# A change to a kernel

A Trainium2 kernel in raw Bass. Each change is traced through the code before it is run; then its result is given, and at the end why.

## The inputs

From the reference program:

~~~python
D_MODEL = 1024
BATCH = 1
SEQ = 256
DEPTH = 2
N_MIXERS = 2
DN_HEADS = 8
DN_HEAD_DIM = 128
DN_DIM = DN_HEADS * DN_HEAD_DIM
DN_CONV = 4
DN_CHUNK = 64
DN_IN = 4 * DN_DIM + 2 * DN_HEADS
MB_HEADS = 8
MB_HEAD_DIM = D_MODEL // MB_HEADS
MB_DIM = MB_HEADS * MB_HEAD_DIM
MB_BLOCK = 256
MB_TOPK = 3
MB_QCHUNK = 16
D_FF = 4 * D_MODEL
RMS_EPS = 1e-6
N_DN_LAYERS = (DEPTH + 1) // 2
N_MB_LAYERS = DEPTH // 2
DEPTH_2 = 1
CHUNK = 64
Q_BLOCK = 128
MEM_LEN = 256
HEAD_DIM = 64
BR_W = 512
N_BRANCH = 4
A_HEADS = BR_W // (2 * HEAD_DIM)
F_HEADS = BR_W // HEAD_DIM
CONV_W = BR_W
CONV_K = 31
SC_W = BR_W
SC_K = 3
IN_COLS = 3 * BR_W + (3 * BR_W + F_HEADS) + 2 * CONV_W + 3 * SC_W
X_HEADS = 4
X_HEAD_DIM = 128
X_W = X_HEADS * X_HEAD_DIM
D_FF_2 = 2816
FFN_K = 3
EPS = 1e-6
_drawn_inputs = setup_inputs
def setup_inputs(seed=0):
    out = dict(first_inputs(seed))
    for name, value in second_inputs(seed + 1).items():
        if name != "x":
            out[name + "_2"] = value
    return out
def setup_inputs(seed=0):
    import zlib
    import numpy as np
    out = dict(_drawn_inputs(seed))
    spreads = {}
    factors = {'dn_out_norm_g': 3.51,
     'b_fgt_2': 33.992,
     'lam_q1_2': 7.963,
     'lam_k1_2': 5.698,
     'lam_k2_2': 5.034,
     'diff_norm_2': 2.888,
     'b_glu_2': 8.0,
     'conv_dw_b_2': 4.078,
     'conv_ln_g_2': 2.929,
     'conv_ln_b_2': 8.0,
     'b_gate_2': 8.0,
     'ffn_dw_b_2': 3.634,
     'mlp_norm_g': 2.805}
    for name, (base, spread) in spreads.items():
        noise = np.random.default_rng([zlib.crc32(name.encode()), seed]).standard_normal(out[name].shape)
        drawn = base * np.exp(spread * noise) if base else spread * noise
        out[name] = __import__('jax').numpy.asarray(drawn.astype(out[name].dtype))
    for name, factor in factors.items():
        out[name] = (out[name] * factor).astype(out[name].dtype)
    return out
~~~

## The kernel

This version passes the check below. Parts that the changes do not touch are left out, as marked.

~~~python
from contextlib import ExitStack
import concourse.bass as bass
from concourse import mybir
F32 = mybir.dt.float32
F32R = mybir.dt.float32r
I32 = mybir.dt.int32
ALU = mybir.AluOpType
ACT = mybir.ActivationFunctionType
AX = mybir.AxisListType.X
P = 128
T = 256
NT = T // P
D = 1024
KT = D // P
RING = 4
RAW = 2
AHEAD = 3
UNIT = 2048
# ... lines 19 to 21 left out
    def __init__(self, sem, value, step=0):
        self.sem, self.value, self.step = sem, value, step
        self.done = (sem, value)
    def at(self, i):
        return self.value + self.step * i if self.step else self.value
class Signal:
    def __init__(self, sem):
        self.sem, self.count = sem, 0
    def next(self):
        self.count += 1
        return Mark(self.sem, self.count)
    def many(self, n):
        return [self.next() for _ in range(n)]
    def loop(self, iterations, n):
        out = [Mark(self.sem, self.count + k + 1, n) for k in range(n)]
        self.count += n * iterations
        return out
class Use:
    def __init__(self, bank, n, step=0):
        self.bank, self.n, self.step, self.ps = bank, n, step, bank.ps
        self.filled, self.freed = bank.filled, bank.freed
        self.done = (bank.freed, n + 1)
# ... lines 44 to 47 left out
        self.ps, self.filled, self.freed, self.count = ps, filled, freed, 0
# ... lines 49 to 57 left out
        self.sem, self.n = sem, 0
# ... lines 59 to 71 left out
    def __init__(self, U, use=None, dst=None, tokens=False, scale=1.0, uses=None):
        self.U, self.use, self.dst, self.tokens, self.scale, self.uses = U, use, dst, tokens, scale, uses
class Norm:
    def __init__(self, act_tile, dve_before, dve_after, pool_tile, g, pe=None, act_parts=None, dve_parts=None,
                 parts=None, ready=None, pe_tile=None, act_part=None, dve_part=None, dve_half=None, hi=None):
        self.act_tile, self.dve_before, self.dve_after = act_tile, dve_before, dve_after
# ... lines 78 to 81 left out
        self.hi = hi
# ... lines 83 to 88 left out
        self.max, self.normalise, self.scaled, self.y_lo = max, normalise, scaled, y_lo
        self.root = root
def build(nc, A, out):
    ctx = ExitStack()
    with ctx:
        def sb(name, shape, dt=F32, c=ctx):
            return c.enter_context(nc.sbuf_tensor(name, shape, dt))
        def sem(name):
            return ctx.enter_context(nc.semaphore(name))
        raw = sb("raw", [P, RAW, UNIT])
        whi = sb("whi", [P, RING, UNIT], F32R)
        wlo = sb("wlo", [P, RING, UNIT], F32R)
# ... lines 101 to 104 left out
        hid_flat = [sb(n_, [P, 4 * T + 32], F32R) for n_ in ("hhi", "hlo")]
        hhi, hlo = (b_[:, at_:at_ + 4 * T].rearrange("p (a b t) -> p a b t", a=2, b=2)
# ... lines 107 to 132 left out
        for b in range(8):
            ps = ctx.enter_context(nc.psum_tensor(f"bank{b}", [P, 512], F32))
            banks.append(Bank(ps, sem(f"filled{b}"), sem(f"freed{b}")))
        G, O = banks[:4], banks[4:]
        raw_in = [sem(f"raw_in{s}") for s in range(RAW)]
        hi_ready, lo_ready, unit_begun = sem("hi_ready"), sem("lo_ready"), sem("unit_begun")
# ... lines 139 to 143 left out
        hid_sq = Signal(sem("hid_sq"))
# ... lines 145 to 147 left out
        hid_lo = Signal(sem("hid_lo"))
# ... lines 149 to 164 left out
        def f32(ap):
            return ap.bitcast(F32)
# ... lines 167 to 190 left out
        def load(sp, U, src, n=0, i=0):
            s = U % RAW
            if U >= RAW:
                sp.wait_ge(lo_ready, at_unit(U - RAW + 1, n, i))
# ... lines 195 to 198 left out
        def split_hi(act, U, n=0, i=0):
            V = U + AHEAD
            if not n and V >= total_units:
                return
            s = V % RING
            r = V % RAW
            act.wait_ge(raw_in[r], 16 * (V // RAW + 1) + (16 * (n // RAW) * i if n else 0))
            if V >= RING:
                act.wait_ge(unit_begun, at_unit(V - RING + 2, n, i))
            nc.scalar.activation(whi[:, s, :], raw[:, r, :], ACT.Copy).then_inc(hi_ready, 1)
        def split_lo(dve, U, n=0, i=0):
            V = U + AHEAD
            if not n and V >= total_units:
                return
            s = V % RING
# ... lines 214 to 219 stand in the diff
            for half, arrived in ((0, first_in), (1, raw_in[0])):
                sp.dma_start(raw[:, 0, FIRST[half]].rearrange("p (k n) -> p k n", k=KT // 2),
                             src[:, 4 * half:4 * half + 4, :]).then_inc(arrived, 16)
        def first_split_hi(act, half):
            act.wait_ge(raw_in[0] if half else first_in, 16)
            nc.scalar.activation(whi[:, 0, FIRST[half]], raw[:, 0, FIRST[half]], ACT.Copy)\
                .then_inc(hi_ready if half else first_hi.sem, 1)
        def first_split_lo(dve, half):
            if half:
                dve.wait_ge(hi_ready, 1)
            else:
                dve.wait_ge(first_hi.sem, first_hi.value)
            nc.vector.tensor_tensor(wlo[:, 0, FIRST[half]], raw[:, 0, FIRST[half]], f32(whi[:, 0, FIRST[half]]),
                                    ALU.subtract).then_inc(lo_ready if half else first_lo.sem, 1)
        def first_product(pe, use, norm):
            wh, wl = wview(whi, 0, KT), wview(wlo, 0, KT)
            pe.wait_ge(use.freed, use.n)
            for half in range(2):
                tiles = [(f, k) for f in range(2) for k in range(4 * half, 4 * half + 4)]
                for q in (half, 2 + half):
                    pe.wait_ge(norm.hi[q].sem, norm.hi[q].value)
                if half:
                    pe.wait_ge(hi_ready, 1)
# ... lines 243 to 250 left out
                if half:
                    pe.wait_ge(lo_ready, 1)
# ... lines 253 to 279 left out
        def narrow_copy(act, use, n):
            act.wait_ge(use.filled, use.n + 1)
            nc.scalar.activation(head_rows[0:n, 0:T], use.ps[0:n, 0:T], ACT.Copy).then_inc(use.freed, 1)
# ... lines 283 to 291 left out
        def after_norm_product(pe, use, wh, wl, ahi, alo, norm):
            def product(f, k, w, x, start=False, stop=False):
                return pe.matmul(use.ps[:, f * T:(f + 1) * T], w[:, k, f * P:(f + 1) * P], x[:, k, :], start=start,
                                 stop=stop, skip_group_check=True)
            for half in range(2):
                tiles = [(f, k) for f in range(2) for k in range(4 * half, 4 * half + 4)]
                for q in (half, 2 + half):
                    pe.wait_ge(norm.hi[q].sem, norm.hi[q].value)
# ... lines 300 to 309 left out
        def gemm_features(pe, U, use, ahi, alo, n=0, i=0, kts=KT, wk0=0, begins=True, norm=None):
            s = U % RING
            pe.wait_ge(lo_ready, at_unit(U + 1, n, i))
# ... lines 313 to 326 left out
        def wide_features(pe, U, uses, n=0, i=0, norm=None, between=None):
            s = U % RING
            pe.wait_ge(lo_ready, at_unit(U + 1, n, i))
# ... lines 330 to 336 left out
            if norm:
                for half in range(2):
                    for q in (half, 2 + half):
                        pe.wait_ge(norm.hi[q].sem, norm.hi[q].value)
# ... lines 341 to 368 left out
        def copy_low(act, dst, uses, copied, i=0, f=None):
# ... lines 370 to 378 left out
        def add_low(dve, dst, uses, copied, i=0, f=None):
            for f in range(2) if f is None else [f]:
                part = dst[:, f * T:(f + 1) * T]
                dve.wait_ge(copied[f].sem, copied[f].at(i))
                nc.vector.tensor_tensor(part, uses[f].ps[:, 0:T], part, ALU.add).then_inc(uses[f].freed, 1)
        def features_part(pe, U, use, ahi, alo, first, last):
            s = U % RING
            if first == 0:
                pe.wait_ge(lo_ready, U + 1)
# ... lines 388 to 397 left out
        def tile_product(pe, U, tok, norm, t):
            s = U % RING
            if t == 0:
                pe.wait_ge(lo_ready, U + 1)
# ... lines 402 to 405 left out
            for half in range(2):
                pe.wait_ge(norm.hi[2 * t + half].sem, norm.hi[2 * t + half].value)
# ... lines 408 to 413 left out
            for half in range(2):
                part = norm.parts[2 * t + half]
# ... lines 416 to 442 left out
        def gemm_tokens(pe, U, use, ahi, alo, between=None):
# ... lines 444 to 457 left out
        def gemm_rows(pe, U, uses, ahi, alo, first=False, last=False, n=0, i=0):
# ... lines 459 to 475 left out
        def gemm_rows_by_tile(pe, Us, uses, operands, ready, first=False, between=None, late=None):
            for t in range(NT):
                ts = slice(t * P, (t + 1) * P)
                for n, U in enumerate(Us):
# ... lines 480 to 486 left out
                    for k in range(2):
                        if late and t == 0 and n == len(Us) - 1:
                            pe.wait_ge(late[k].sem, late[k].value)
                        for c in range(2):
# ... lines 491 to 493 left out
                            done = n == len(Us) - 1 and k == 1
# ... lines 495 to 567 left out
        def load_gain(pool, g, units=0):
# ... lines 569 to 601 left out
        def transposed_norm(src, g_ap, src_ready, dst_hi, dst_lo, spread=None):
# ... lines 603 to 607 left out
            hi = x_hi.many(4)
# ... lines 609 to 622 left out
            def dve_after(dve, t):
                for k in range(2):
                    dve_half(dve, t, k)
# ... lines 626 to 638 left out
            def part(dst, q):
# ... lines 640 to 670 left out
        def add_normed_rows(uses, g_ap):
# ... lines 672 to 681 left out
            def dve_before(dve, t):
                gain_loaded(dve, g)
                for k in range(2):
                    use, squared = uses[2 * t + k], r.ss[2 * t + k]
                    if k:
                        dve_mean_square(dve, r, t)
                    dve.wait_ge(squared.sem, squared.value)
                    nc.vector.tensor_tensor(norm_x[:, t, HALF[k]], use.ps[:, :], gain_buf(g)[:, HALF[k]], ALU.mult)\
                        .then_inc(use.freed, 1)
            def dve_after(dve, t):
                for use in uses[2 * t:2 * t + 2]:
                    dve.wait_ge(use.freed, use.n + 1)
                dve.wait_ge(r.rs[t].sem, r.rs[t].value)
                for k in range(2):
                    nc.vector.scalar_tensor_tensor(h[:, t, HALF[k]], norm_x[:, t, HALF[k]],
                                                   nrs[:, r.c + t:r.c + t + 1], h[:, t, HALF[k]],
                                                   ALU.mult, ALU.add).then_inc(marks[2 * t + k].sem, 1)
            return Norm(act_tile, dve_before, dve_after, lambda pool, t: pool_root(pool, r, t), g,
                        ready=lambda t, k: marks[2 * t + k].done)
        def norm_in_place(src_ready, g_ap):
# ... lines 702 to 709 left out
            def dve_after(dve, t):
                dve.wait_ge(r.rs[t].sem, r.rs[t].value)
                gain_loaded(dve, g)
                for k in range(2):
                    nc.vector.scalar_tensor_tensor(h[:, t, HALF[k]], h[:, t, HALF[k]],
                                                   nrs[:, r.c + t:r.c + t + 1], gain_buf(g)[:, HALF[k]],
                                                   ALU.mult, ALU.mult).then_inc(marks[2 * t + k].sem, 1)
# ... lines 717 to 729 left out
        def dve_tiles(dve, *chain):
            for t in range(NT):
                dve_tile_of(dve, t, *chain)
# ... lines 733 to 744 left out
        def dve_hand_over(dve, add, norm, last, kv=None):
# ... lines 746 to 797 left out
        def mlp(up, down, norm):
# ... lines 799 to 818 left out
            def act_a(act, U, p_, uses, hi_, re_, copied, n=0, i=0):
# ... lines 820 to 823 left out
                nc.scalar.activation(hid_r[:, p_, :], hid_r[:, p_, :], ACT.Relu).then_inc(re_.sem, 1)
# ... lines 825 to 838 left out
            def pe_f(pe):
# ... lines 840 to 843 left out
                with pe.Fori(0, loop) as i:
                    wide_features(pe, L[0], ul[0], 4, i)
                    pe.wait_ge(hid_lo.sem, lo_s[1].value + 2 * i)
# ... lines 847 to 851 left out
                pe.wait_ge(hid_lo.sem, lo_s[1].value + 2 * loop)
# ... lines 853 to 919 left out
        def deltanet_in(norm):
            W = A["dn_w_in"][0]
            units = [unit(features(W, 256 * u)) for u in range(12)]
# ... lines 923 to 928 left out
            first_tap, silus = a2d.many(12), Signal(sem("dn_silu")).many(12)
            squares = Signal(sem("dn_square")).many(8)
            al, e1, e2, l1 = Signal(sem("dn_scalar_act")).many(4)
            z_d, u_d, g_d = Signal(sem("dn_scalar_dve")).many(3)
            roots = dict(zip((1, 0), Signal(sem("dn_root")).many(2)))
            gates_spread = Signal(sem("dn_gates_spread")).many(4)
# ... lines 935 to 945 left out
            def act_square_sums(act, x):
                act.wait_ge(uss[x].filled, uss[x].n + 1)
                nc.scalar.activation(sum_rows[x], uss[x].ps[:, :], ACT.Copy).then_inc(uss[x].freed, 1)
# ... lines 949 to 955 left out
            def pe_in(pe):
                for u in range(12):
                    if u == 0:
                        first_product(pe, uses[0], norm)
# ... lines 960 to 968 stand in the diff
                        pe_square_sums(pe, 1)
                        pe.wait_ge(tables_built, 1)
                        pe.wait_ge(g_d.sem, g_d.value)
# ... lines 972 to 984 left out
            def act_square(act, u):
                act.wait_ge(silus[u].sem, silus[u].value)
                s2 = slice(2 * u, 2 * u + 2)
# ... lines 988 to 998 stand in the diff
                    for f in range(2):
                        ft = 2 * u + f
                        ins = nc.scalar.activation(qkv[:, ft, :], uses[u].ps[:, f * T:(f + 1) * T], ACT.Copy,
# ... lines 1002 to 1059 left out
            def dve_square_means(dve, x):
                dve.wait_ge(ust[x].filled, ust[x].n + 1)
                turned = ust[x].ps[:, :].rearrange("p (j t c r) -> p j t c r", j=2, t=NT, c=4)
                heads = msn[:, 16 * x:16 * x + 16].rearrange("p (t c j) -> p j t c", t=NT, c=4)
# ... lines 1064 to 1096 left out
        def deltanet_chains(proj):
# ... lines 1098 to 1118 left out
            moved, cleared = Signal(sem("dn_block_moved")).many(4), Signal(sem("dn_block_cleared")).many(4)
            blocks_turned = Signal(sem("dn_blocks_turned"))
            turned = [blocks_turned.many(4) for s in range(5)]
            nbk_d = Signal(sem("dn_nbk")).next()
            egc_a, kl_a = Signal(sem("dn_decay")).many(2)
            kdec_d = Signal(sem("dn_decay_dve")).next()
            rq_d = Signal(sem("dn_query_roots")).next()
            keys_spread = Signal(sem("dn_keys_spread")).many(4)
            keys_staged, keys_hi = (Signal(sem(n_)).next() for n_ in ("dn_keys_staged", "dn_keys_hi"))
            ident_in = Signal(sem("dn_ident_in")).many(4)
            b_done = Signal(sem("dn_b_done")).many(4)
            z_silu = Signal(sem("dn_z_silu")).next()
            o_ss, o_ms, o_rt = (Signal(sem(n_)).many(2) for n_ in ("dn_o_squares", "dn_o_means", "dn_o_roots"))
            on_d = [Signal(sem(f"dn_on{g}")).many(2) for g in range(2)]
            y_hi, y_lo = ([Signal(sem(f"dn_y_{w}{g}")).many(2) for g in range(2)] for w in ("hi", "lo"))
            q_d = Signal(sem("dn_qs")).many(2)
# ... lines 1135 to 1324 left out
            def act_key_rows(act):
                act.wait_ge(uT.filled, uT.n + 1)
                nc.scalar.activation(row_parts[:, 0:P], uT.ps[:, 0:P], ACT.Copy).then_inc(keys_hi.sem, 1)
            def act_ident(act, c):
                act.wait_ge(uG[c].freed, uG[c].n + 1)
                nc.scalar.activation(xt[c][:, :, 0:64], bc3(block_ident, 4), ACT.Copy).then_inc(ident_in[c].sem, 1)
            def act_turned(act, c, use):
                act.wait_ge(use.filled, use.n + 1)
                nc.scalar.activation(flat(xi_[c]), use.ps[:, 0:256], ACT.Copy).then_inc(use.freed, 1)
# ... lines 1334 to 1356 left out
            def act_levels(act):
                for s in range(6):
                    for c in range(4):
# ... lines 1360 to 1362 left out
                        nc.scalar.activation(flat(yb_[c])[rows], use.ps[rows, 0:256], ACT.Copy).then_inc(use.freed, 1)
# ... lines 1364 to 1375 left out
            def act_copy(act, dst, use):
                act.wait_ge(use.filled, use.n + 1)
                nc.scalar.activation(flat(dst), use.ps[:, :], ACT.Copy).then_inc(use.freed, 1)
# ... lines 1379 to 1384 left out
            def act_output(act):
# ... lines 1386 to 1410 left out
                for g in range(2):
                    for pr in range(2):
                        act.wait_ge(uY[g][pr].freed, uY[g][pr].n + 1)
                        nc.scalar.activation(parts[g][pr][0], ytmp(g, pr), ACT.Copy).then_inc(y_hi[g][pr].sem, 1)
# ... lines 1415 to 1436 left out
            def dve_key_rows(dve):
                dve.wait_ge(keys_hi.sem, keys_hi.value)
                nc.vector.tensor_tensor(row_parts[32:48, 0:P], uT.ps[32:48, 0:P], f32(row_parts[32:48, 0:P]),
                                        ALU.subtract).then_inc(uT.freed, 1)
# ... lines 1441 to 1491 left out
            def dve_levels(dve):
# ... lines 1493 to 1500 left out
                for s in range(6):
# ... lines 1502 to 1513 left out
                            move_block(c - 1)
                    if s < 4:
# ... lines 1516 to 1523 stand in the diff
                    n = 4 * g + hd
                    ins = nc.vector.tensor_scalar(vb[g][t][:, hd, :], blk(uV[g][t], hd), beta[:, t, n:n + 1], None, ALU.mult)
                ins.then_inc(uV[g][t].freed, 1)
            def dve_output(dve):
# ... lines 1528 to 1566 left out
                for n in range(5):
# ... lines 1568 to 1578 left out
                    if n:
                        g, pr = pairs_[n - 1]
                        dve.wait_ge(y_hi[g][pr].sem, y_hi[g][pr].value)
                        nc.vector.tensor_tensor(parts[g][pr][1], ytmp(g, pr), f32(parts[g][pr][0]), ALU.subtract)\
                            .then_inc(y_lo[g][pr].sem, 1)
# ... lines 1584 to 1592 left out
            def pool_f(pool):
                for g in range(2):
                    hs = slice(4 * g, 4 * g + 4)
# ... lines 1596 to 1598 left out
            return Part(pe=pe_f, act=act_f, dve=dve_f, pool=pool_f, on_d=on_d[0], y=y_lo, parts=parts[0] + parts[1],
                        pe_turn=pool_first)
        def rows_gemm(W, operands, ready, inner=None):
# ... lines 1602 to 1605 left out
            def pe_f(pe):
# ... lines 1607 to 1609 left out
                    gemm_rows(pe, us[k], acc, *operands[k], first=(k == 0))
                if inner:
                    inner.pe(pe)
# ... lines 1613 to 1629 stand in the diff
            return ap.rearrange("p (f t) -> p f t", f=2)
        def block_of(W, c0, bank, dst=None, tokens=False, scale=1.0, row=0):
            return Block(U=unit(features(W, c0, row)), use=bank.use(), dst=dst, tokens=tokens, scale=scale)
# ... lines 1633 to 1637 left out
        def block_copy(act, b):
            act.wait_ge(b.use.filled, b.use.n + 1)
            nc.scalar.activation(b.dst, b.use.ps[:, :], ACT.Copy, scale=b.scale).then_inc(b.use.freed, 1)
# ... lines 1641 to 1649 left out
        def attend(e, q_use, k_use, v_use, q, k, v, n_lane, kind, slopes=None, ydst=None,
# ... lines 1651 to 1765 left out
            def act_turn(act, lanes=range(n_lane)):
                for x in [x for x in t_lanes if x in lanes]:
                    act.wait_ge(ut[x].filled, ut[x].n + 1)
                    nc.scalar.activation(buf[x], ut[x].ps[:, 0:W_], ACT.Copy).then_inc(ut[x].freed, 1)
# ... lines 1770 to 1896 left out
        def attention_dve(dve, a, e):
            if e == a.e + 1:
                a.max(dve)
            elif e == a.e + 2:
                a.normalise(dve)
            elif e == a.e + 4:
                (a.scaled if a.diff else a.y_lo)(dve)
            elif e == a.e + 5 and a.diff:
                a.y_lo(dve)
# ... lines 1906 to 1913 left out
        def moba(norm, WO):
            W = A["mb_w_in"][0]
# ... lines 1916 to 1922 left out
            heads = []
# ... lines 1924 to 1978 left out
        def forget_gates(norm):
            un, ug, uc, ur = O[0].use(), O[0].use(), O[1].use(), O[2].use()
            rows_staged, rows_hi, row_select = (Signal(sem(n_)).next() for n_ in
# ... lines 1982 to 2010 left out
            def dve_f(dve):
# ... lines 2012 to 2037 left out
                nc.vector.tensor_tensor(lf, lt[0], lt[3], ALU.subtract).then_inc(f_d.sem, 1)
# ... lines 2039 to 2052 left out
            def act_rows(act):
                act.wait_ge(ur.filled, ur.n + 1)
                nc.scalar.activation(row_parts[:, :], ur.ps[:, 0:T], ACT.Copy, scale=-1.0).then_inc(rows_hi.sem, 1)
# ... lines 2056 to 2060 left out
            def act_select(act):
                nc.scalar.activation(gate_rows, row_of[:, 0:8].unsqueeze(2).broadcast_to((P, 8, P)),
                                     ACT.Copy).then_inc(row_select.sem, 1)
            return Part(rows=(pe_rows, act_rows, dve_rows, act_select, ur, row_select), pe=pe_f, act=act_f, dve=dve_f, pe_cum=pe_cum, dve_cum=dve_cum, uc=uc, pe_turn=pe_turn,
                        act_copy=act_copy)
        def block2(norm, gates0):
            W = A["w_in_2"][0]
# ... lines 2068 to 2074 left out
            CONV, SHORT, TRIO, MIX = 0, 4, 10, 22
            LN = MIX + 7
# ... lines 2077 to 2089 left out
            ys_d, ys_h, ys_lo = (Signal(sem(n_)).next() for n_ in ("short_f32", "short_hi", "short_lo"))
# ... lines 2091 to 2121 left out
            def dve_short_lo(dve):
                dve.wait_ge(ys_h.sem, ys_h.value)
                nc.vector.tensor_tensor(blo[:, 12:16, :].rearrange("p f t -> p (f t)"), sbb,
                                        f32(bhi[:, 12:16, :].rearrange("p f t -> p (f t)")),
                                        ALU.subtract).then_inc(ys_lo.sem, 1)
# ... lines 2127 to 2138 left out
            def dve_glu(dve, j):
                b, fs = S[CONV + 2 + j], slice(2 * j, 2 * j + 2)
# ... lines 2141 to 2144 left out
            for n in range(4):
                base = 0 if n < 2 else 1536
                for j in range(3):
                    S.append(block_of(W, base + 512 * j + 256 * (n % 2), bank(), trio_views(n)[j], j == 2,
                                      0.125 if j == 0 else 1.0))
# ... lines 2150 to 2156 stand in the diff
            y_conv = tap_done.many(len(taps))[-1]
            u_ready = Signal(sem("conv_u_ready")).many(2)
            def dve_taps(dve, n):
                if n == 0:
                    dve.wait_ge(u_ready[1].sem, u_ready[1].value)
                for j, f in taps[quota[n]:quota[n + 1]]:
# ... lines 2163 to 2178 left out
            added = Signal(sem("branch_added"))
            prods, hi_m, lo_m = [added.many(1) for j in range(4)], [], []
            sg = [[common[:, 0:512], common[:, 512:1024]], [common[:, 1024:1536], common[:, 6776:7288]]]
            macc = [common[:, 7288:7800]] + [common[:, 1024 + 512 * j:1536 + 512 * j] for j in range(1, 4)]
            heads, acc, gate_uses, ln = [], [], {}, []
            gate_at, branch_at, rows_at = {}, {}, {}
# ... lines 2185 to 2188 left out
            for item in order:
                norm_bank()
                if isinstance(item, tuple):
# ... lines 2192 to 2195 left out
                    continue
                if item == 0:
                    for n in range(4):
# ... lines 2199 to 2202 left out
                        heads.append(attend(
# ... lines 2204 to 2210 left out
                            ydst=(lambda part, _, n=n: (bhi, blo)[part][:, 2 * n:2 * n + 2, :].rearrange(
                                "p f t -> p (f t)")) if diff else
                            (lambda part, p_, m=m: (bhi, blo)[part][:, 4 + 2 * m + p_, :])))
# ... lines 2214 to 2220 stand in the diff
                    S.append(block_of(WG, D * g + 256 * j, bank()))
                    gate_uses[j, g] = S[-1].use
                if j in (1, 2):
                    if j == 1:
                        acc.extend(b.use() for b in O)
                    rows_at[len(S)] = j - 1
# ... lines 2227 to 2234 stand in the diff
            r_p = Signal(sem("conv_root")).next()
            r_d, n_d, s_a, y_lo = (Signal(sem(n_)).next()
                                   for n_ in ("conv_root_diag", "conv_normed", "conv_hi", "conv_lo"))
# ... lines 2238 to 2289 left out
            def act_silu(act):
# ... lines 2291 to 2296 left out
                nc.scalar.activation(bhi[:, 8:12, :], conv_y, ACT.Copy).then_inc(s_a.sem, 1)
            def dve_lo(dve):
                dve.wait_ge(s_a.sem, s_a.value)
                nc.vector.tensor_tensor(blo[:, 8:12, :], conv_y, f32(bhi[:, 8:12, :]), ALU.subtract)\
                    .then_inc(y_lo.sem, 1)
            branch_ready = [heads[0].ready + heads[1].ready, heads[2].ready + heads[3].ready,
                            [y_lo.done], [ys_lo.done]]
            def act_gate(act, e):
# ... lines 2305 to 2307 left out
                if g > 1 or j > 1:
                    m = prods[j + 2][0] if j < 2 else prods[j - 2][2 if g > 1 else 0]
                    act.wait_ge(m.sem, m.value)
                for f in range(2):
                    c = 8 * g + 2 * j + f
                    ins = nc.scalar.activation(sg[j % 2][g % 2][:, f * T:(f + 1) * T], use.ps[:, f * T:(f + 1) * T],
# ... lines 2314 to 2319 stand in the diff
                for place, c in enumerate(BRANCHES[b]):
                    n = 2 * b + c
                    p_ = 2 * b + place
# ... lines 2323 to 2328 stand in the diff
                    nc.vector.tensor_tensor(sg_, uses[c].ps[:, :], sg_, ALU.mult).then_inc(uses[c].freed, 1)
                    dve.wait_ge(uses[c].freed, uses[c].n + 1)
                    if p_ == 1:
                        dve.wait_ge(uses[0].freed, uses[0].n + 1)
                    else:
                        dve.wait_ge(prods[j][p_ - 2].sem, prods[j][p_ - 2].value)
                    nc.vector.tensor_tensor(macc[j], macc[j], sg_, ALU.add).then_inc(prods[j][p_ - 1].sem, 1)
            def pe_f(pe):
                for e, b in enumerate(S):
                    if e in rows_at:
                        j = rows_at[e]
                        pe.wait_ge(lo_m[j].sem, lo_m[j].value)
                        gemm_rows(pe, b.U, acc, hhi[:, j % 2], hlo[:, j % 2], first=(j == 0))
                    elif e in branch_at:
                        j, half = branch_at[e]
# ... lines 2344 to 2350 left out
                    else:
                        late = [a for a in heads if a.diff and e == a.e + 3]
                        block_product(pe, b, norm=None if e else norm,
                                      between=(lambda pe: late[0].turn(pe, [2])) if late else None)
# ... lines 2355 to 2362 left out
                    for a in heads:
                        attention_pe(pe, a, e)
                    if e == LN:
                        pe_mean(pe)
                    elif e == LN + 2:
                        pe_var(pe)
# ... lines 2369 to 2375 stand in the diff
                        attention_act_early(act, a, e)
                    split_hi(act, b.U)
                    for a in heads:
                        attention_act_late(act, a, e)
                    if e == LN + 5:
# ... lines 2381 to 2397 left out
                    elif e == TRIO + 4:
                        gates0.rows[3](act)
                    if e == TRIO + 1:
# ... lines 2401 to 2407 stand in the diff
                            .then_inc(hi_m[j].sem, 1)
                split_hi(act, last_rows[0])
# ... lines 2410 to 2421 stand in the diff
                        dve_short_lo(dve)
                    if e == LN + 3:
                        dve_var(dve)
                    if CONV + 2 <= e < SHORT:
                        dve_glu(dve, e - CONV - 2)
                    elif SHORT + 4 <= e < TRIO:
# ... lines 2428 to 2433 stand in the diff
                        gates0.dve_cum(dve)
                    elif e == SHORT + 5:
                        gates0.rows[2](dve)
                    if SHORT <= e < LN - 1:
                        dve_taps(dve, e - SHORT)
                    if e == LN + 1:
# ... lines 2440 to 2446 stand in the diff
                                                f32(hhi[:, j % 2].rearrange("p k n -> p (k n)")),
                                                ALU.subtract).then_inc(lo_m[j].sem, 1)
                split_lo(dve, last_rows[0])
            def pool_f(pool):
# ... lines 2451 to 2457 left out
                heads[0].root(pool)
                heads[1].root(pool)
                pool_root(pool)
            return Part(pe=pe_f, act=act_f, dve=dve_f, pool=pool_f, acc=acc, last=last_rows[1])
        def memory_block(j, norm):
# ... lines 2463 to 2467 left out
            def act_f(act):
                act.wait_ge(b.use.filled, b.use.n + 1)
                dst = xk[:, 2 * j:2 * j + 2, :] if j < 2 else xv[:, :, 256 * (j - 2):256 * (j - 1)]
                nc.scalar.activation(dst, two(b.use.ps[:, :]), ACT.Copy).then_inc(b.use.freed, 1)
            return Part(pe=pe_f, act=act_f, last=b.use, y=b.U)
        def cross_attention(norm, kv):
            W = A["w_xq_2"][0]
# ... lines 2475 to 2497 left out
            def act_f(act):
                split_hi(act, blocks[0].U)
# ... lines 2500 to 2507 left out
                split_hi(act, blocks[1].U)
                a.y_hi(act, [1])
            def dve_f(dve):
                split_lo(dve, blocks[0].U)
                a.max(dve, FIRST_LANES)
                a.normalise(dve, FIRST_LANES)
# ... lines 2514 to 2521 stand in the diff
        def conv_mlp(norm):
            W, WD = A["w_up_2"][0], A["w_down_2"][0]
            FF = WD.shape[0]
# ... lines 2525 to 2567 left out
            def act_hi(act, b, i):
                act.wait_ge(b.pr.sem, b.pr.at(i))
                nc.scalar.activation(hhi[:, b.p].rearrange("p k n -> p (k n)"), prod[b.p], ACT.Copy)\
                    .then_inc(b.hi.sem, 1)
# ... lines 2572 to 2589 left out
            def dve_block(dve, b, i):
# ... lines 2591 to 2593 left out
                dve.wait_ge(b.hi.sem, b.hi.at(i))
                nc.vector.tensor_tensor(hlo[:, b.p].rearrange("p k n -> p (k n)"), prod[b.p],
                                                    f32(hhi[:, b.p].rearrange("p k n -> p (k n)")),
                                                    ALU.subtract).then_inc(b.lo.sem, 1)
# ... lines 2598 to 2631 left out
            z_y, z_mid, z_pr, z_hi, z_lo = (Signal(sem(f"ffn_last_{n_}")).many(2)
# ... lines 2633 to 2636 left out
            def pe_last(pe):
                wide_features(pe, z.us[0], z.uses[0])
                sl_ = z.us[1] % RING
                pe.wait_ge(lo_ready, z.us[1] + 1)
# ... lines 2641 to 2649 left out
            def act_last(act):
# ... lines 2651 to 2656 left out
                for f in range(2):
                    act.wait_ge(z_pr[f].sem, z_pr[f].value)
                    nc.scalar.activation(hhi[:, z.p, f, :], z_part(prod[z.p], f), ACT.Copy).then_inc(z_hi[f].sem, 1)
# ... lines 2660 to 2672 left out
            def dve_last_lo(dve, f):
                dve.wait_ge(z_hi[f].sem, z_hi[f].value)
                nc.vector.tensor_tensor(hlo[:, z.p, f, :], z_part(prod[z.p], f), f32(hhi[:, z.p, f, :]), ALU.subtract)\
                    .then_inc(z_lo[f].sem, 1)
# ... lines 2677 to 2687 left out
            def pe_f(pe):
# ... lines 2689 to 2691 left out
                pe.wait_ge(b0.lo.sem, b0.lo.value)
                gemm_rows(pe, d0, acc, hhi[:, 0], hlo[:, 0], first=True)
                with pe.Fori(0, loop) as i:
                    for k in range(4):
                        pe_block(pe, lb[k], i)
                        pe.wait_ge(hid_lo.sem, b1.lo.value + k + 4 * i)
                        q = (k + 1) % 2
                        gemm_rows(pe, L[3 * k + 2], acc, hhi[:, q], hlo[:, q], n=12, i=i)
                prev = hid_lo.sem, b1.lo.value + 4 * loop
# ... lines 2701 to 2746 left out
        def narrow(n, loaded, hi_m, lo_m):
            def act_f(act):
                act.wait_ge(loaded, 16)
                act.wait_ge(narrow_padded, 1)
                nc.scalar.activation(smh[:, :, 0:n], smr[:, :, 0:n], ACT.Copy).then_inc(hi_m.sem, 1)
            def dve_f(dve):
                dve.wait_ge(hi_m.sem, hi_m.value)
                nc.vector.tensor_tensor(sml[:, :, 0:n], smr[:, :, 0:n], f32(smh[:, :, 0:n]),
                                        ALU.subtract).then_inc(lo_m.sem, 1)
            return Part(act=act_f, dve=dve_f)
        def turned_constants():
# ... lines 2758 to 2765 left out
            def act_f(act):
# ... lines 2767 to 2769 left out
                nc.scalar.activation(fc[:, 3 * P:3 * P + g_rows[3]], use.ps[:, 3 * P:3 * P + g_rows[3]],
                                     ACT.Copy).then_inc(use.freed, 1)
# ... lines 2772 to 2787 left out
        def pool_load_memory(pool):
            done = chains_dn.on_d[1]
            pool.wait_ge(done.sem, done.value)
# ... lines 2791 to 2816 left out
        sm1, sm_lo = sm_hi.next(), Signal(sem("narrow_lo_1")).next()
        sm2, sm_lo2 = sm_hi.next(), Signal(sem("narrow_lo_2")).next()
        def pairs(n):
            return [(bhi[:, 2 * k:2 * k + 2, :], blo[:, 2 * k:2 * k + 2, :]) for k in range(n)]
        constants = turned_constants()
# ... lines 2822 to 2845 left out
        fg_weights = narrow(8, fg_in, sm2, sm_lo2)
# ... lines 2847 to 2883 left out
        def _(act):
# ... lines 2885 to 2895 left out
            split_hi(act, -2)
            split_hi(act, -1)
            constants.act(act)
# ... lines 2899 to 2905 left out
            act_hand_over(act, norm_mlp1, block1.last)
            mlp1.act(act)
            act_tiles(act, norm_final, norm_mix)
# ... lines 2909 to 2921 stand in the diff
            out_cross.act(act)
            act_hand_over_of_two(act, add_cross, norm_ffn, out_cross.last)
            ffn.act(act)
            act_tiles(act, out_rows)
        @block.vector
        def _(dve):
            norm_dn.dve_before(dve, 0)
            norm_dn.dve_half(dve, 0, 0)
            norm_dn.dve_before(dve, 1)
            norm_dn.dve_half(dve, 0, 1)
            norm_dn.dve_after(dve, 1)
# ... lines 2933 to 2939 left out
            split_lo(dve, -2)
            split_lo(dve, -1)
            constants.dve(dve)
# ... lines 2943 to 2953 left out
            norm_mix.dve_before(dve, 0)
            add_mlp1.dve_before(dve, 1)
            norm_mix.dve_after(dve, 0)
# ... lines 2957 to 2968 stand in the diff
            cross.dve(dve)
            out_cross.dve(dve)
            dve_hand_over_of_two(dve, add_cross, norm_ffn, out_cross.last)
            ffn.dve(dve)
            dve_tiles(dve, out_rows)
# ... lines 2974 to 3090 left out
~~~

## The check

Each version is built for the chip and then run in the instruction-level simulator with its race detector on. The run must end, and the outputs must be finite and agree with the reference within bounds. A version can fail by a data race, a semaphore race, a deadlock, NaN or inf, wrong values, a read of memory that it has not written, or a refusal by the build. The simulator fills memory that was never written with NaN and refuses most reads of bytes that still belong to an earlier tile. The race detector takes semaphore waits and drains, with what follows from them, as order. Queue order serves between TensorE's matmuls and transposes, except in the row-tile case below; on another engine it does not order a compute instruction's write after an earlier compute instruction's read, whatever the distance. It also counts as data races, when nothing orders them, two engines on one PSUM bank and 32-partition quadrant, reads included; two matmuls from different row tiles of one tiling mode into one bank and quadrant; and two Pool instructions in which different Q7 cores both read or both write the same 16 partitions, the cores being counted from each operand's start partition. A wait on an engine's compute instruction covers its earlier compute instructions. Most reads of SBUF or PSUM bytes last written under another tensor's name are refused, padding included.

## Change 1, to the kernel above

~~~diff
--- before.py
+++ after.py
@@ -214,6 +214,13 @@
             dve.wait_ge(hi_ready, at_unit(V + 1, n, i))
             nc.vector.tensor_tensor(wlo[:, s, :], raw[:, V % RAW, :], f32(whi[:, s, :]),
                                     ALU.subtract).then_inc(lo_ready, 1)
+        def split_lo_half(dve, U, half):
+            V = U + AHEAD
+            s, part = V % RING, slice(half * UNIT // 2, (half + 1) * UNIT // 2)
+            dve.wait_ge(hi_ready, V + 1)
+            ins = nc.vector.tensor_tensor(wlo[:, s, part], raw[:, V % RAW, part], f32(whi[:, s, part]), ALU.subtract)
+            if half:
+                ins.then_inc(lo_ready, 1)
         first_in, first_hi, first_lo = sem("first_in"), Signal(sem("first_hi")).next(), Signal(sem("first_lo")).next()
         FIRST = [slice(0, UNIT // 2), slice(UNIT // 2, UNIT)]
         def first_load(sp, src):
@@ -960,9 +967,9 @@
                     else:
                         gemm_features(pe, units[u], uses[u], xhi, xlo)
                     if u == 0:
-                        constants.pe(pe)
                         pe.wait_ge(sm_lo.sem, sm_lo.value)
                         narrow_product(pe, una)
+                        constants.pe(pe)
                     elif u == 2:
                         narrow_turn(pe, una, uba, 16)
                     elif u == 9:
@@ -988,11 +995,11 @@
                 nc.scalar.activation(sq[:, s2, :], qkv[:, s2, :], ACT.Square).then_inc(squares[u].sem, 1)
             def act_in(act):
                 for u in range(12):
-                    split_hi(act, units[u])
                     if u >= 10:
                         act_square_sums(act, 11 - u)
                     if u == 1:
                         narrow_copy(act, una, 16)
+                    split_hi(act, units[u])
                     if u:
                         finish_unit(act, u - 1)
                     act.wait_ge(uses[u].filled, uses[u].n + 1)
@@ -1516,8 +1523,8 @@
                         turn(s, 3)
                     elif s == 4:
                         move_block(3)
-                    if s < 2:
-                        split_lo(dve, z[s].U)
+                    if s < 4:
+                        split_lo_half(dve, z[s // 2].U, s % 2)
             def dve_values(dve, g, t):
                 dve.wait_ge(uV[g][t].filled, uV[g][t].n + 1)
                 for hd in range(4):
@@ -1613,17 +1620,20 @@
                 gemm_rows_by_tile(pe, us[early:], acc, operands[early:], ready[early:], first=(early == 0))
             def act_f(act):
                 for k, u in enumerate(us[:-1]):
-                    split_hi(act, u)
                     if inner and k == 0:
                         act_tiles(act, inner)
-                    elif inner and k == 1:
+                    split_hi(act, u)
+                    if inner and k == 1:
                         inner.act_parts(act)
             def dve_f(dve):
                 for k, u in enumerate(us[:-1]):
+                    if inner and k == 0:
+                        for t in range(NT):
+                            inner.dve_before(dve, t)
+                        for t in range(NT):
+                            inner.dve_after(dve, t)
                     split_lo(dve, u)
-                    if inner and k == 0:
-                        dve_tiles(dve, inner)
-                    elif inner and k == 1:
+                    if inner and k == 1:
                         inner.dve_parts(dve)
             return Part(pe=pe_f, act=act_f, dve=dve_f, acc=acc, last=us[-1])
         def two(ap):
@@ -2150,7 +2160,7 @@
             assert len(S) == MIX
             scores_at = [TRIO + 2 + 3 * n for n in range(4)]
             taps = [(j, f) for j in range(31) for f in range(4)]
-            quota = [7, 7, 7, 7, 5, 5] + [0, 7, 9] + [1, 4, 8] + [1, 4, 8] + [2, 4, 7] + [5, 6, 5, 5, 5, 5]
+            quota = [7, 7, 7, 7, 5, 5] + [0, 9, 2] + [4, 8, 2] + [4, 8, 2] + [4, 8, 2] + [4, 7, 6, 6, 5, 5]
             quota = [sum(quota[:n]) for n in range(len(quota) + 1)]
             assert len(quota) == LN - SHORT and quota[-1] == len(taps)
             tap_done = Signal(sem("conv_tap"))
@@ -2214,7 +2224,7 @@
                 branch_at[len(S)] = (item, 0)
                 S.append(Block(U=unit(features(WB, 256 * item)), uses=[G[2].use(), bank().use()]))
             for j in range(4):
-                prods[j] += added.many(2)
+                prods[j] += added.many(2 if j < 3 else 1)
                 for g in (2, 3):
                     norm_bank()
                     gate_at[len(S)] = (j, g)
@@ -2227,8 +2237,9 @@
                     S.append(Block(U=unit(rows(WO, 256 * (j - 1)))))
                 branch_at[len(S)] = (j, 1)
                 S.append(Block(U=unit(features(WB, 256 * j, row=D)), uses=[G[3].use(), bank().use()]))
-                hi_m.append(hid_sq.next())
-                lo_m.append(hid_lo.next())
+                if j < 3:
+                    hi_m.append(hid_sq.next())
+                    lo_m.append(hid_lo.next())
             last_rows = [unit(rows(WO, 256 * 2)), unit(rows(WO, 256 * 3))]
             um, uvv, ur = ln
             sq_a = a2t.next()
@@ -2314,6 +2325,27 @@
                                                ACT.Sigmoid, bias=b_gate[:, c:c + 1])
                 ins.then_inc(use.freed, 1)
             BRANCHES = [(0, 1), (1, 0)]
+            last_product = Signal(sem("mix_last_product")).next()
+            last_sum, last_hi, last_lo = (Signal(sem(f"mix_last_{n_}")).many(2) for n_ in ("sum", "hi", "lo"))
+            def last_part(ap, f):
+                return ap[:, f * T:(f + 1) * T]
+            def dve_last_sum(dve, use, sg_):
+                dve.wait_ge(prods[3][1].sem, prods[3][1].value)
+                for f, done in enumerate((last_product.done, use.done)):
+                    nc.vector.tensor_tensor(last_part(sg_, f), last_part(use.ps, f), last_part(sg_, f), ALU.mult)\
+                        .then_inc(done[0], 1)
+                    dve.wait_ge(*done)
+                    nc.vector.tensor_tensor(last_part(macc[3], f), last_part(macc[3], f), last_part(sg_, f), ALU.add)\
+                        .then_inc(last_sum[f].sem, 1)
+            def act_last_hi(act):
+                for f in range(2):
+                    act.wait_ge(last_sum[f].sem, last_sum[f].value)
+                    nc.scalar.activation(hhi[:, 1, f, :], last_part(macc[3], f), ACT.Copy).then_inc(last_hi[f].sem, 1)
+            def dve_last_lo(dve):
+                for f in range(2):
+                    dve.wait_ge(last_hi[f].sem, last_hi[f].value)
+                    nc.vector.tensor_tensor(hlo[:, 1, f, :], last_part(macc[3], f), f32(hhi[:, 1, f, :]), ALU.subtract)\
+                        .then_inc(last_lo[f].sem, 1)
             def dve_branches(dve, e):
                 j, b = branch_at[e]
                 uses = S[e].uses
@@ -2323,6 +2355,9 @@
                     gate, sg_ = gate_uses[j, n], sg[j % 2][c]
                     dve.wait_ge(uses[c].filled, uses[c].n + 1)
                     dve.wait_ge(gate.freed, gate.n + 1)
+                    if j == 3 and p_ == 3:
+                        dve_last_sum(dve, uses[c], sg_)
+                        continue
                     if p_ == 0:
                         nc.vector.tensor_tensor(macc[j], uses[c].ps[:, :], sg_, ALU.mult).then_inc(uses[c].freed, 1)
                         continue
@@ -2369,7 +2404,7 @@
                     elif e == LN + 4:
                         pe_spread(pe)
                 gemm_rows_by_tile(pe, last_rows, acc, [(hhi[:, p_], hlo[:, p_]) for p_ in range(2)],
-                                  [[x.done] for x in lo_m[2:]])
+                                  [[lo_m[2].done], []], late=last_lo)
             def act_f(act):
                 for e, b in enumerate(S):
                     for a in heads:
@@ -2401,7 +2436,9 @@
                         act_short_hi(act)
                     if e == LN + 2:
                         act_square(act)
-                    if e in branch_at and branch_at[e][1]:
+                    if branch_at.get(e) == (3, 1):
+                        act_last_hi(act)
+                    elif e in branch_at and branch_at[e][1]:
                         j = branch_at[e][0]
                         act.wait_ge(prods[j][2].sem, prods[j][2].value)
                         nc.scalar.activation(hhi[:, j % 2].rearrange("p k n -> p (k n)"), macc[j], ACT.Copy)\
@@ -2410,12 +2447,17 @@
             def dve_f(dve):
                 for e, b in enumerate(S):
                     for a in heads:
-                        attention_dve(dve, a, e)
+                        if e == a.e + 2:
+                            a.normalise(dve)
+                    for a in heads:
+                        if e != a.e + 2:
+                            attention_dve(dve, a, e)
                     if e == LN + 5:
                         dve_norm(dve)
                     elif e == LN + 6:
                         dve_lo(dve)
-                    split_lo(dve, b.U)
+                    if e != LN + 4:
+                        split_lo(dve, b.U)
                     if e == TRIO:
                         dve_short_conv(dve)
                     elif e == TRIO + 2:
@@ -2428,6 +2470,8 @@
                         dve_short_product(dve, e - SHORT - 4)
                     elif e in branch_at:
                         dve_branches(dve, e)
+                    if e == LN + 4:
+                        split_lo(dve, b.U)
                     if e == CONV + 2:
                         gates0.dve(dve)
                     elif e == SHORT + 2:
@@ -2440,7 +2484,9 @@
                         dve_centre(dve)
                     elif e == LN + 3:
                         dve_root_diag(dve)
-                    if e in branch_at and branch_at[e][1]:
+                    if branch_at.get(e) == (3, 1):
+                        dve_last_lo(dve)
+                    elif e in branch_at and branch_at[e][1]:
                         j = branch_at[e][0]
                         dve.wait_ge(hi_m[j].sem, hi_m[j].value)
                         nc.vector.tensor_tensor(hlo[:, j % 2].rearrange("p k n -> p (k n)"), macc[j],
@@ -2514,8 +2560,8 @@
                 a.max(dve, LAST_LANES)
                 a.normalise(dve, LAST_LANES)
                 a.y_lo(dve, [0])
+                a.y_lo(dve, [1])
                 split_lo(dve, blocks[1].U)
-                a.y_lo(dve, [1])
             def pe_ahead(pe):
                 tile_product(pe, blocks[0].U, tok, norm, 0)
             return Part(pe=pe_f, act=act_f, dve=dve_f, ready=[[r] for r in a.ready], ahead=pe_ahead)
@@ -2909,13 +2955,13 @@
             split_hi(act, mlp1.last)
             norm_mix.act_part(act, 0)
             norm_mix.act_part(act, 1)
+            fg_weights.act(act)
             split_hi(act, kv2.y)
             kv2.act(act)
             norm_mix.act_part(act, 2)
             norm_mix.act_part(act, 3)
             split_hi(act, kv3.y)
             kv3.act(act)
-            fg_weights.act(act)
             mix.act(act)
             act_hand_over_of_two(act, add_mix, norm_cross, mix.last)
             cross.act(act)
@@ -2957,12 +3003,12 @@
             dve_tile_of(dve, 1, norm_final, norm_mix)
             norm_mix.dve_part(dve, 0)
             norm_mix.dve_part(dve, 1)
+            fg_weights.dve(dve)
             split_lo(dve, mlp1.last)
             split_lo(dve, kv2.y)
             norm_mix.dve_part(dve, 2)
             norm_mix.dve_part(dve, 3)
             split_lo(dve, kv3.y)
-            fg_weights.dve(dve)
             dve.wait_ge(causal_mask.sem, causal_mask.value)
             mix.dve(dve)
             dve_hand_over_of_two(dve, add_mix, norm_cross, mix.last)
~~~

### Trace

1. Hunks in order.
 - `split_lo_half` added: halves of `wlo[:, s]`, reads `raw`, `whi`; waits `hi_ready`, increments `lo_ready` on the second half only.
 - `pe_in`: `constants.pe` moves after `narrow_product`.
 - `act_in`: `split_hi` moves after `act_square_sums` and `narrow_copy`.
 - `dve_levels`: two whole splits become four halves at s = 0..3.
 - `rows_gemm`: inner tiles go before the unit 0 split on ACT and DVE; DVE order becomes before(0), before(1), after(0), after(1).
 - `quota` renumbered.
 - `prods[3]`, `hi_m`, `lo_m` shortened; `last_*` signals and four functions added.
 - `dve_branches`, `pe_f`, `act_f`, `dve_f` in `block2` use them; normalise goes first; the split at LN+4 goes after the branches.
 - `cross_attention`: `y_lo [1]` precedes the split.
 - `fg_weights` moves earlier on ACT and DVE.

2. `split_lo_half`: UNIT = 2048, so the parts are 0:1024 and 1024:2048. `dve.wait_ge(hi_ready, V + 1)` matches `at_unit(V + 1)` if that is the plain count outside loops; `features_part` uses `pe.wait_ge(lo_ready, U + 1)` the same way. However, mlp1 has a loop earlier; unit numbers after it presumably include the iterations, as `tile_product` and `pe_last` also use U + 1. The guard `V >= total_units` is dropped, but z units lie mid-kernel.

3. Does the half-1 increment cover half 0? Only half 1 increments `lo_ready`. A wait on an engine's compute instruction covers its earlier compute instructions, so PE's wait on `lo_ready` covers both, and so does the load's wait before overwriting `raw`. Must the wlo slot be free when half 0 writes? `hi_ready` at V + 1 follows ACT's `unit_begun` wait at V - RING + 2, meaning unit V-4's successor has begun. That is the protection the whole split uses. s//2 and s%2 give (0,0),(0,1),(1,0),(1,1): two `lo_ready` increments, as before. Closed for order.

4. Does delaying z[1]'s split to level 3 stall anything? The split of z[0] at V = z0+3 now lands at s=1, z[1]'s at s=3. Consumers of z0+3 and z1+3 are PE units after z[0], z[1] by three units. ACT's `split_hi` for later z units needs `raw`, loaded after `lo_ready`. If ACT issues `split_hi(z[2])` within its levels before level 3 copies, it would wait for raw of V = z2+3, whose load waits `lo_ready` of z1+3-ish. ACT's levels lines 1360 to 1375 are left out. With RAW = 2, z[1]+3's raw load needs z[0]+3-1 split, earlier. z[2]+3's needs lo of z[0]+3, done at s=1. Whatever ACT places, DVE at s=1 half 1 needs only z[0]. A cycle would require ACT splitting z[2] or later within its levels, which the old z loop `s < 2` gives no sign of.

5. `pe_in`: at u = 0 the narrow product now precedes `constants.pe`. It waits `sm_lo`, from DVE's first narrow. DVE top order: `split_lo(-2)`, `split_lo(-1)`, `constants.dve`; lines 2933 to 2939 hold the narrow part. On ACT: `split_hi(-1)`, `constants.act(act)`, then lines 2899 to 2905.

6. Question: can PE wait for `sm_lo` while ACT or DVE waits for `constants.pe` before producing it? `constants.act` does `fc[:, 3 * P:...] = activation(use.ps[:, ...])` with `.then_inc(use.freed, 1)`: it reads the PSUM that `constants.pe` fills, so it must wait on `use.filled`. If the first narrow's `act` stood after `constants.act`, PE and ACT would deadlock. The narrow for dn (16 columns, `sm1`) is in left-out lines: 2885 to 2895 or 2899 to 2905 on ACT. The old order `constants.pe` then wait `sm_lo` is compatible with both. In the unchanged `narrow` function, ACT waits `loaded` and `narrow_padded` only.

7. Placement evidence: the narrow must precede `deltanet_in`'s `act_in`, whose u=1 `narrow_copy` waits for the narrow product. `constants.act` follows directly after `split_hi(act, -1)`, and lines 2899 to 2905 still have to contain proj.act, chains, out and others. The deciding lines are left out; the diff does not touch them. The move also agrees with ACT: in the new `act_in`, at u = 1 `narrow_copy` precedes `split_hi`. No failure is shown.

8. `act_in` order: at u = 1 ACT waits for una, needing the narrow product after gemm u = 0. That needs units ≤ 0, already split (V = 3 after u=0). No need of V=4. At u = 10, `act_square_sums(1)` waits on `uss[1].filled`; PE does `pe_square_sums(pe, 1)` under `u == 9` after gemm 9, needing units 9, split at u = 6. It also needs squares up to unit 7 or so, produced in `finish_unit`/`act_square` at earlier u. At u=11, `act_square_sums(0)`: uss[0] is filled by PE after u=10 presumably, whose unit 10 was split at u=7. Units 12, 13 remain unneeded. Before the change the same wait stood only one split later. Closed.

9. `rows_gemm`: ACT does `act_tiles(inner)` before `split_hi(us[0])`. The inner tiles need `inner` inputs from earlier work, not this gemm. Which split is delayed? us[0]+3. The PE early gemms use us[0], us[1], split already. inner is a Norm with `dve_before`, `dve_after`. Does new order before(0), before(1), after(0), after(1) deadlock with ACT's `act_tile(t)`? `dve_before(1)` runs mean square of t=1 from ACT's sums; ACT tile 1 could wait on DVE only through after(0) if scratch is shared. The start of `dve` uses `norm_dn.dve_before(0)`, `dve_half(0,0)`, `dve_before(1)`, so overlap across t exists there. Scratch reuse in `act_tile` is left out; `norm_x[:, t]`, `r.rs[t]` and `nrs` columns are per t. No fault shown.

10. Quota sums. First: 7·4+5+5 = 38. [0,9,2] = 11 → 49. [4,8,2] three times = 42 → 91. [4,7,6,6,5,5] = 33 → 124. 31·4 = 124. Length 6+3+9+6 = 24, old 6+3+9+6 = 24. The assert closes. A tap before its u_ready: unchanged. In-flight distance between taps is handled by `tap_done` in left-out lines.

11. `prods`: each begins with one, from `added.many(1)`; adding 2 makes indices 0..2, for j = 3 adding 1 makes 0..1. `added` is one counter, so values must match DVE order: at j = 3 the second branch, p_ = 2 increments prods[3][1], then p_ = 3 goes to `dve_last_sum`, which increments none of `added`. Nothing follows on `added`. `act_gate` uses `prods[j-2][...]` for j ≥ 2, so prods[3][2] is never indexed. Good.

12. `dve_last_sum`: the p_ = 3 use is `uses[0]` by BRANCHES[1] = (1, 0), c = 0. `dve_branches` waits filled and gate.freed, then `dve_last_sum` waits prods[3][1]. `use.done` is (freed, n+1). f = 0: multiply `sg_` half 0, inc `last_product`, wait, add into macc half 0, inc `last_sum[0]`. f = 1 the same with `use.freed`. `last_product = Signal(...).next()` is a Mark with value 1, `.done` a (sem, value) tuple. `uses[0]` freed only on f=1, covering f=0's read. PE after that waits freed. macc at index 3 differs from `sg` regions? macc[3] = common[:, 2560:3072]; sg is 0:1536 and 6776:7288. Disjoint.

13. `last_sum` many(2) share one semaphore, values 1 and 2; all DVE. ACT waits 1, writes hhi[:, 1, 0, :], then 2. Is hhi[:, 1] free? Its former reader is the rows gemm for j = 1. The old copy at j = 3 wrote hhi[:, 3 % 2] after waiting only prods[3][2]. That order came from DVE having waited on PE's branch products after those rows. `dve_branches` waits `uses[c].filled` for branch (3,1) before it calls `dve_last_sum`, and PE issues that branch after rows_at of j=2 (rows index 1) . For j=1 rows entry, `rows_at[len(S)] = j - 1` = 0 uses hhi[:,0]; at j=2 it is 1, reading hhi[:,1]; it precedes branch (2,1), so the chain holds. macc half shape is [P,256] and hhi[:, 1, f, :] is [P,256]. f32r output from ACT as before. `dve_last_lo` likewise writes hlo[:,1,f,:].

14. PE: `gemm_rows_by_tile(pe, last_rows, acc, operands, [[lo_m[2].done], []], late=last_lo)`. In it `late and t == 0 and n == len(Us) - 1` waits `late[k]` for k in 0, 1: hhi[:,1,k]. lo_m has three entries, lo_m[2] exists. The passing function already has `late`, unused in printed calls here. The `rows_at` entries of `pe_f` use lo_m[0], lo_m[1] only. `hid_sq`/`hid_lo` lose one each in count and in increments: act/dve take the `(3, 1)` arm. Consistent for later users.

15. ACT: `branch_at.get(e) == (3, 1)` waits last_sum from DVE at the same e; DVE's `dve_branches(e)` is before `dve_last_lo` in the same e. ACT's `split_hi(last_rows[0])` follows; DVE's split for e preceded. No cycle.

16. `normalise` first: all a with e == a.e+2 run, then the others; `attention_dve`'s +2 arm is not doubled. Heads are three apart (scores_at steps 3): at one e, a.e+2 of head n+1 meets a.e+5 of head n. normalise of n+1 now precedes y_lo of n when diff. Does normalise n+1 overwrite what y_lo of n reads? Buffers of heads are left out (lines 1651 to 1765). y_lo(n) reads y parts made by `scaled` at a.e+4, and ACT's hi. The normalise writes probabilities of head n+1. y_lo waits for ACT's hi at e = a.e+5; ACT early/late runs y_hi before or after turns of n+1. No dependency of y_hi on DVE normalise is adverse, since normalise waits on exps of n+1. Can exps of n+1 on ACT precede y_hi(n), which needs `scaled`, done? ACT waits nothing on y_lo(n) visibly. Closed as far as printed.

17. LN+4: `split_lo(b.U)` now after the `dve_branches`. At LN+4, is e a branch? DVE waits there for branch products filled by PE with unit b.U, split at earlier e (V = U+3). gate.freed waits on ACT's gate at earlier entry. ACT between: `split_hi(b.U)` needs raw of V, loaded already after lo of V-2. ACT never needs lo of V before LN+6's. PE at LN+4 does `pe_spread`, needing DVE's `dve_root_diag` at LN+3. No cycle.

18. `cross_attention`: ACT order `split_hi(blocks[1])`, then `a.y_hi([1])`; DVE now waits y_lo[1] first, which needs that y_hi. ACT's split needs raw V, whose load needs lo of V-2 = blocks[0].U+2 or so, done already. No cycle.

19. `fg_weights`: ACT waits `fg_in` 16 and narrow_padded; writes smh[:, :, 0:8], reads smr. An earlier reader of smh, the dn narrow product, is long complete; the wait chain through norms orders that. Now DVE fg part runs before `split_lo(mlp1.last)`; ACT's fg follows `split_hi(mlp1.last)` and norm_mix.act_part(0), (1). DVE waits hi_m. act_parts 0,1 come from DVE dve_tile_of, and need `dve_part`s? `dve_part(0)`, `(1)` precede fg on DVE and consume act's. Loading: `fg_in` DMA must be issued by then; that issuer is left out, but the dma into smr needs only the dn narrow finished. If it sat on the SP queue behind unit loads needing lo_ready past mlp1.last+3, DVE would block before splitting it. The name `pool_load_memory` shows Pool loads exist; no printed line puts fg on the stream queue. Closed as far as printed.

20. The printed lines give counts that match and no cycle. The riskiest new access is the half copy into `hhi[:, 1]` and PE's late read, closed by `late[k]` waits and the branch (3,1) filled wait. Residual doubt lies in the hidden placement of the first narrow against `constants.act`, and of the `fg_in` load. The forecast is a pass.

Verdict before the run: it passes the check (chance of passing: 73 in 100).

### Result

The version passed the check. It also gave the right result on a Trainium2 chip.

## Why change 1 passed

A near version deadlocked:

~~~text
DeadlockException: Deadlock detected!
simulate(): machine quiescent with 53 timeline(s) still parked — deadlock:
  core 0 I-11270: parked on SemWait { wait: SyncWait { sync_type: semaphore, id: 107, ant_name: Some("freed3"), wait_mode: sem_ge_imm, wait_value: Some(52), wait_reg: None }, receive_overhead_ns: 29 }
  core 0 I-11289:
~~~

From that version to this one:

~~~diff
--- before.py
+++ after.py
@@ -2326,14 +2326,14 @@
                 ins.then_inc(use.freed, 1)
             BRANCHES = [(0, 1), (1, 0)]
-            last_product, last_sum, last_hi, last_lo = (Signal(sem(f"mix_last_{n_}")).many(2)
-                                                        for n_ in ("product", "sum", "hi", "lo"))
+            last_product = Signal(sem("mix_last_product")).next()
+            last_sum, last_hi, last_lo = (Signal(sem(f"mix_last_{n_}")).many(2) for n_ in ("sum", "hi", "lo"))
             def last_part(ap, f):
                 return ap[:, f * T:(f + 1) * T]
             def dve_last_sum(dve, use, sg_):
                 dve.wait_ge(prods[3][1].sem, prods[3][1].value)
-                for f in range(2):
-                    ins = nc.vector.tensor_tensor(last_part(sg_, f), last_part(use.ps, f), last_part(sg_, f), ALU.mult)
-                    ins.then_inc(last_product[f].sem, 1)
-                    dve.wait_ge(last_product[f].sem, last_product[f].value)
+                for f, done in enumerate((last_product.done, use.done)):
+                    nc.vector.tensor_tensor(last_part(sg_, f), last_part(use.ps, f), last_part(sg_, f), ALU.mult)\
+                        .then_inc(done[0], 1)
+                    dve.wait_ge(*done)
                     nc.vector.tensor_tensor(last_part(macc[3], f), last_part(macc[3], f), last_part(sg_, f), ALU.add)\
                         .then_inc(last_sum[f].sem, 1)
@@ -2342,5 +2342,5 @@
                     act.wait_ge(last_sum[f].sem, last_sum[f].value)
                     nc.scalar.activation(hhi[:, 1, f, :], last_part(macc[3], f), ACT.Copy).then_inc(last_hi[f].sem, 1)
-            def dve_last_lo(dve, use):
+            def dve_last_lo(dve):
                 for f in range(2):
                     dve.wait_ge(last_hi[f].sem, last_hi[f].value)
@@ -2486,5 +2486,5 @@
                         dve_root_diag(dve)
                     if branch_at.get(e) == (3, 1):
-                        dve_last_lo(dve, b.uses[0])
+                        dve_last_lo(dve)
                     elif e in branch_at and branch_at[e][1]:
                         j = branch_at[e][0]
~~~

The riskiest spot is the release of the last branch's bank. `BRANCHES` gives `(1, 0)` for b = 1, so p_ = 3 has c = 0, and `uses=[G[3].use(), bank().use()]` makes that use bank 3. The ordinary path releases a bank with `.then_inc(uses[c].freed, 1)`, but the new path leaves by `continue` after `dve_last_sum`, so that function must release it.

In this version the second multiply does. The pair is `(last_product.done, use.done)`, and `use.done` is `(bank.freed, n + 1)`, so `.then_inc(done[0], 1)` raises `freed3` once, after both halves are read. `dve.wait_ge(*done)` also orders the add behind that multiply.

The near version sent both multiplies to `last_product[f].sem`. Its `dve_last_lo` received the use, but the body, which is the same in both versions, never touches it. So `freed3` ended one short.

The message shows I-11270 parked on `freed3` at 52. It does not name the engine; likely it is PE's wait `use.freed, use.n` before bank 3's next filling. The other parked timelines likely follow from it.

The rule is in the code: each `Use` raises its bank's `freed` by one, and later uses wait for that count.

The trace in hindsight. The forecast was right. Step 12 decided it: "f = 1 the same with `use.freed`", so the bank is released after both reads. Step 20 nevertheless ranked the half copy into `hhi[:, 1]` as riskiest; the near run shows the release was the fragile part.

False: step 2, "mlp1 has a loop earlier". ACT issues `constants.act` before `mlp1.act`, and the matching `constants.pe` sits in the deltanet's `pe_in`, which opens with `first_product`. So mlp1 comes after the deltanet.

Steps 4, 6, 7, 9, 16 and 19 rested partly on left-out lines: ACT's levels, the first narrow, shared norm scratch, the heads' buffers and the `fg_in` load. The pass settles those doubts for this schedule.

To carry over. When a special case leaves the ordinary path by `continue`, list the semaphore increments that path made and check that each one that a later wait still counts, above all the PSUM bank's `freed`, is still made exactly once and after the last read.
